# A change to a kernel

A Trainium2 kernel in Tile for eight cores. Each change is traced through the code before it is run; then its result is given, and at the end why.

## The inputs

From the reference program:

~~~python
D_MODEL = 2048
BATCH = 1
SEQ = 256
DEPTH = 1
CHUNK = 64
N_MEM = 256
MIX_WIDTH = D_MODEL
CONV_CH = MIX_WIDTH // 2
CONV_WIDTH = 31
SGU_CH = MIX_WIDTH - CONV_CH
SGU_GROUPS = 8
SGU_GROUP_DIM = SGU_CH // SGU_GROUPS
GMLP_CHUNK = 128
XA_HEADS = 4
XA_HEAD_DIM = D_MODEL // XA_HEADS
D_FF = 5632
MACARON_SCALE = 0.5
RMS_EPS = 1e-6
LN_EPS = 1e-5
kernel_name = "hybrid_conformer_conv_gmlp_macaron"
_drawn_inputs = setup_float32
def setup_float32(seed: int = 0) -> dict:
    key = jax.random.key(0)
    ks = jax.random.split(key, 32)
    L, D, F = DEPTH, D_MODEL, D_FF
    def nrm(k, shape, fan_in):
        return jax.random.normal(k, shape, jnp.float32) * (fan_in ** -0.5)
    def gain(k, shape):
        return 1.0 + 0.05 * jax.random.normal(k, shape, jnp.float32)
    def bias(k, shape, s=0.02):
        return s * jax.random.normal(k, shape, jnp.float32)
    return {
        "x": jax.random.normal(ks[0], (BATCH, SEQ, D), jnp.float32),
        "mem": jax.random.normal(ks[1], (BATCH, N_MEM, D), jnp.float32),
        "ffn1_norm": gain(ks[2], (L, D)),
        "ffn1_w_in": nrm(ks[3], (L, D, 2 * F), D),
        "ffn1_w_out": nrm(ks[4], (L, F, D), F),
        "mix_norm": gain(ks[5], (L, D)),
        "w_mix_in": nrm(ks[6], (L, D, 2 * CONV_CH + 2 * SGU_CH), D),
        "conv_w": nrm(ks[7], (L, CONV_WIDTH, CONV_CH), CONV_WIDTH),
        "conv_b": bias(ks[8], (L, CONV_CH)),
        "conv_ln_g": gain(ks[9], (L, CONV_CH)),
        "conv_ln_b": bias(ks[10], (L, CONV_CH)),
        "sgu_ln_g": gain(ks[11], (L, SGU_CH)),
        "sgu_ln_b": bias(ks[12], (L, SGU_CH)),
        "sgu_w": nrm(ks[13], (L, SGU_GROUPS, GMLP_CHUNK, GMLP_CHUNK), GMLP_CHUNK),
        "sgu_b": 1.0 + 0.1 * jax.random.normal(ks[14], (L, SGU_GROUPS, GMLP_CHUNK), jnp.float32),
        "out_norm_conv": gain(ks[15], (L, CONV_CH)),
        "out_norm_sgu": gain(ks[16], (L, SGU_CH)),
        "w_mix_out": nrm(ks[17], (L, MIX_WIDTH, D), MIX_WIDTH),
        "xattn_norm": gain(ks[18], (L, D)),
        "mem_norm": gain(ks[19], (L, D)),
        "w_q": nrm(ks[20], (L, D, D), D),
        "w_kv": nrm(ks[21], (L, D, 2 * D), D),
        "w_o": nrm(ks[22], (L, D, D), D),
        "ffn2_norm": gain(ks[23], (L, D)),
        "ffn2_w_in": nrm(ks[24], (L, D, 2 * F), D),
        "ffn2_w_out": nrm(ks[25], (L, F, D), F),
        "final_norm": gain(ks[26], (D,)),
    }
def setup_float32(seed=0):
    import zlib
    import numpy as np
    out = dict(_drawn_inputs(seed))
    spreads = {}
    factors = {'conv_b': 2.772,
     'conv_ln_b': 5.714,
     'sgu_ln_g': 3.541,
     'sgu_ln_b': 8.0,
     'xattn_norm': 8.0,
     'mem_norm': 8.0,
     'ffn2_norm': 3.941}
    for name, (base, spread) in spreads.items():
        noise = np.random.default_rng([zlib.crc32(name.encode()), seed]).standard_normal(out[name].shape)
        drawn = base * np.exp(spread * noise) if base else spread * noise
        out[name] = __import__('jax').numpy.asarray(drawn.astype(out[name].dtype))
    for name, factor in factors.items():
        out[name] = (out[name] * factor).astype(out[name].dtype)
    return out
def setup_inputs():
    return {k: jnp.asarray(v).astype(jnp.bfloat16) for k, v in setup_float32(0).items()}
~~~

## The kernel

This version passes the check below. Parts that the changes do not touch are left out, as marked.

~~~python
from contextlib import ExitStack, contextmanager
import concourse.bass as bass
import concourse.tile as tile
from concourse import mybir
from concourse.masks import make_identity
BF = mybir.dt.bfloat16
H = mybir.dt.float16
F32 = mybir.dt.float32
I32 = mybir.dt.int32
ALU = mybir.AluOpType
ACTF = mybir.ActivationFunctionType
AX = mybir.AxisListType
GROUPS = [list(range(8))]
ALL8 = ("core_a", "core_b", "hbm")
D = 2048
KT = 16
# ... lines 17 to 19 left out
def input_shard_spec():
    v = (None, ALL8)
    return {
# ... lines 23 to 35 left out
        "sgu_b": (None, ALL8, None),
        "out_norm_conv": v,
        "out_norm_sgu": v,
        "w_mix_out": (None, None, ALL8),
        "w_q": (None, None, ("core_a", "core_b")),
# ... lines 41 to 48 stand in the diff
        lat, pe, tmin = next(g)
        live.append([max(lat, tmin), prio, pe, g])
    t = 0.0
    while live:
        now = [x for x in live if x[0] <= t + 0.05]
# ... lines 54 to 64 stand in the diff
    nc = tc.nc
    V, A, G, T, S = nc.vector, nc.scalar, nc.gpsimd, nc.tensor, nc.sync
    ET = mybir.EngineType
    pid_s = S.partition_id()
    pid_v = V.partition_id()
    with ExitStack() as es:
        es.enter_context(nc.allow_non_contiguous_dma(reason="small vectors"))
        const = es.enter_context(tc.tile_pool(name="const", bufs=1))
        wpool = es.enter_context(tc.tile_pool(name="wpool", bufs=1))
        act = es.enter_context(tc.tile_pool(name="act", bufs=1))
        work = es.enter_context(tc.tile_pool(name="work", bufs=2))
# ... lines 76 to 92 stand in the diff
        S.dma_start(out=vec1[:], in_=ins["ffn1_norm"][0, :].rearrange("(k p) -> k p", p=128))
        xn_t = act.tile([128, 2, D], BF, name="xn", tag="natA")
        xn = [xn_t[:, 0, :], xn_t[:, 1, :]]
        load(xn[0], ins["x"][0, 0:128, :])
        idf = const.tile([128, 128], F32, name="idf")
        make_identity(nc, idf[:])
        idb = const.tile([128, 128], BF, name="idb")
        V.tensor_copy(out=idb[:], in_=idf[:])
        idh = const.tile([128, 128], H, name="idh")
        V.tensor_copy(out=idh[:], in_=idf[:])
        onesf = const.tile([128, 128], F32, name="onesf")
        V.memset(onesf[:], 1.0)
        onesb = const.tile([128, 128], BF, name="onesb")
# ... lines 106 to 108 left out
        vecs = const.tile([64, 128], BF, name="vecs")
        V.memset(vecs[:], 0.0)
        apad = const.tile([128, 30 + 256], H, name="apad")
        V.memset(apad[:, 0:30], 0.0)
        sel = const.tile([128, 64], F32, name="sel")
        V.tensor_copy(out=sel[:], in_=idf[:, bass.ds((pid_v % 2) * 64, 64)])
# ... lines 115 to 118 left out
        def ffn_loads(pre, w_in, w_out):
            wv = w_in[0].rearrange("(k p) f -> p k f", p=128)
            win, wout, todo = [], [], []
            def one_in(gu, c0, cn, off, kc):
                if len(win) <= kc:
                    win.append(wpool.tile([128, 8, 1408], BF, name=f"{pre}win{kc}", tag=f"win{kc}"))
                load(
                    win[kc][:, :, off : off + cn],
                    wv[:, kc * 8 : kc * 8 + 8, bass.ds(pid_s * FPC + (gu * 5632 + c0), cn)],
                )
            def one_out(k):
                kp = 128 if k < 5 else 64
                t = wpool.tile([128, D], BF, name=f"{pre}wout{k}", tag=f"wout{k}")
                if k == 5:
                    G.memset(t[64:128, :], 0.0)
                load(t[:kp, :], w_out[0, F0[k] : F0[k] + kp, :])
                wout.append(t)
            for (gu, c0, cn), off in zip(SEG, OFF):
                for kc in range(2):
                    todo.append(lambda gu=gu, c0=c0, cn=cn, off=off, kc=kc: one_in(gu, c0, cn, off, kc))
            for k in range(6):
                todo.append(lambda k=k: one_out(k))
            return win, wout, todo
        win1, wout1, todo = ffn_loads("f1", ins["ffn1_w_in"], ins["ffn1_w_out"])
        todo[0]()
        todo[1]()
        load(xn[1], ins["x"][0, 128:256, :])
# ... lines 146 to 148 left out
        for h in range(2):
            t = const.tile([128, 256], BF, name=f"xso{h}")
            S.dma_start(out=t[:], in_=ins["x"][0, h * 128 : (h + 1) * 128, bass.ds(pid_s * 256, 256)])
            xs_own.append(t)
        wmi = wpool.tile([128, KT, 4, 128], BF, name="wmi")
        wmiv = ins["w_mix_in"][0].rearrange("(k p) f -> p k f", p=128)
# ... lines 155 to 190 stand in the diff
            return vT[:, row[nm] + i : row[nm] + i + 1]
        def rpow(out, ss, scale, eps, n=1):
# ... lines 193 to 216 stand in the diff
            for nm, (shape, tag) in bufs.items():
                ex[nm] = act.tile(shape, H, name=nm, tag=tag)
            with tc.collective(
                replica_groups=GROUPS, shared_outs=[ex[n][:] for n in bufs], sems=len(bufs), stream=stream
            ) as c:
# ... lines 222 to 235 stand in the diff
        def off_g(f):
            return f * 128 if f < 2 else 640 + (f - 2) * 128
        def off_u(f):
            return 256 + f * 128 if f < 2 else 1024 + (f - 2) * 128
        def new_hid():
            hid = work.tile([128, 6, 128], H, name="hid")
            V.memset(hid[64:128, 5, :], 0.0)
            return hid
        def hid_evac(hid, f, gp, up, Rb):
            n = 128 if f < 5 else 64
            g = work.tile([128, 128], F32, name="ff_g", tag="w512", bufs=8)
            V.tensor_tensor(g[:n, :], gp, Rb[:n, :], ALU.mult)
            u = work.tile([128, 128], F32, name="ff_u", tag="w512", bufs=8)
            V.tensor_tensor(u[:n, :], up, Rb[:n, :], ALU.mult)
            th = work.tile([128, 128], F32, name="ff_th", tag="w512", bufs=8)
            A.activation(th[:n, :], g[:n, :], ACTF.Tanh, scale=0.5)
            V.tensor_tensor(u[:n, :], g[:n, :], u[:n, :], ALU.mult)
            V.scalar_tensor_tensor(hid[:n, f, :], th[:n, :], 1.0, u[:n, :], ALU.add, ALU.mult)
        def ffn_tile(win, xk, Rb, hid, f):
            ps = psA.tile([128, 2, 128], F32, name="ffps", tag="a")
            if f < 5:
                in_mm(win, xk, ps[:, 0, :], off_g(f))
                in_mm(win, xk, ps[:, 1, :], off_u(f))
                hid_evac(hid, f, ps[:, 0, :], ps[:, 1, :], Rb)
            else:
                in_mm(win, xk, ps[:, 0, :], 512)
                hid_evac(hid, f, ps[64:128, 0, :], ps[0:64, 0, :], Rb)
        def out_T(wout, hid, send, q):
            ps = psA.tile([128, 4, 128], F32, name="fops", tag="a")
            for c in range(4):
# ... lines 266 to 277 stand in the diff
            V.tensor_tensor(t1[:], r[:, 0:4, :], r[:, 4:8, :], ALU.add)
            t2 = work.tile([128, 2, 256], H, name="s8b", tag="w1k", bufs=5)
            V.tensor_tensor(t2[:], t1[:, 0:2, :], t1[:, 2:4, :], ALU.add)
            t3 = work.tile([128, 256], F32, name="s8c", tag="w1k", bufs=5)
            V.tensor_tensor(t3[:], t2[:, 0, :], t2[:, 1, :], ALU.add)
            return t3
        def x_pay(x, gname):
            pay = work.tile([128, 258], H, name="xpay", tag="pay", bufs=3)
            sq = work.tile([128, 2, 128], BF, name="xsq", tag="w512", bufs=8)
            A.activation(sq[:], x[:], ACTF.Square)
            for c in range(2):
                V.tensor_scalar(pay[:, c * 128 : c * 128 + 128], x[:, c, :], gcol(gname, c), None, ALU.mult)
            return pay, sq
        def x_send(pay, sq, nm):
# ... lines 292 to 299 stand in the diff
            V.tensor_reduce(out=st[:], in_=v, axis=AX.X, op=ALU.add)
            return st
        def bcast_rows(cols, n):
            dg = work.tile([128, 2, 128], F32, name="bdg", tag="w1k", bufs=5)
            for i in range(n):
                V.tensor_scalar(dg[:, i, :], idf[:], cols[:, i : i + 1], None, ALU.mult)
            ps = psB.tile([128, 2, 128], F32, name="bps", tag="s")
            T.matmul(ps[:, 0:n, :], onesf[:], dg[:, 0:n, :], start=True, stop=True)
            return ps
        def recv_x(nm):
            st = recv_stat(nm, 256, 1)
            r = work.tile([128, 1], F32, name="rx")
            rpow(r[:], st[:], 1.0 / D, RMS_EPS)
            e = ex[nm]
# ... lines 314 to 316 left out
        def rb_of(r):
            ps = bcast_rows(r, 1)
            Rb = work.tile([128, 128], F32, name="Rb")
            A.copy(Rb[:], ps[:, 0, :])
            return Rb
        x1, x2, x3, x3n, Rx, hid1, xres = {}, {}, {}, {}, {}, {}, {}
        xT = act.tile([128, KT, 256], H, name="xT", tag="xT")
        g1T = const.tile([128, 16], F32, name="g1T")
        gch = const.tile([128, 1], F32, name="gch")
        diag = const.tile([128, 31, 128], BF, name="diag")
# ... lines 327 to 333 stand in the diff
            r0 = 0
            for nm, src, n in [
                ("mem", ins["mem_norm"][0, :], 16),
                ("mix", ins["mix_norm"][0, :], 2),
                ("xattn", ins["xattn_norm"][0, :], 2),
                ("ffn2", ins["ffn2_norm"][0, :], 2),
                ("gconv", ins["out_norm_conv"][0, :], 1),
                ("gsgu", ins["out_norm_sgu"][0, :], 1),
            ]:
                G.dma_start(out=vecs[r0 : r0 + n, :], in_=src.rearrange("(k p) -> k p", p=128))
                row[nm] = r0
                r0 += n
            G.dma_start(out=vecs[r0 : r0 + 31, :], in_=ins["conv_w"][0, :, :])
            row["convw"] = r0
            def bload(nm, src, n):
                t = const.tile([128, n], BF, name=nm)
                G.dma_start(out=t[:], in_=src.partition_broadcast(128))
                w[nm] = t
            w["sw"] = const.tile([128, 128], BF, name="sw")
            G.dma_start(out=w["sw"][:], in_=ins["sgu_w"][0, 0, :, :])
            for nm, src in [("cb", ins["conv_b"][:, :]), ("sb", ins["sgu_b"][0, :, :])]:
                w[nm] = const.tile([128, 128], BF, name=nm)
                G.memset(w[nm][:], 0.0)
                G.dma_start(out=w[nm][0:1, :], in_=src)
            bload("clg", ins["conv_ln_g"][0, :], 128)
            bload("clb", ins["conv_ln_b"][0, :], 128)
            bload("slg", ins["sgu_ln_g"][0, :], 128)
            bload("slb", ins["sgu_ln_b"][0, :], 128)
            bload("gfin", ins["final_norm"][:], 256)
# ... lines 363 to 371 left out
        def residuals():
            for h in range(2):
                pt = psB.tile([128, 2, 128], BF, name="xrp", tag="s")
# ... lines 375 to 382 left out
        def ffn1():
            yield (0, 0.3, 0)
            pv1 = psB.tile([128, 16], BF, name="pv1", tag="s")
            T.transpose(pv1[:], vec1[:], idb[0:16, 0:16])
            V.tensor_copy(out=g1T[:], in_=pv1[:])
            rr = work.tile([128, 2], F32, name="xrr")
            for h in range(2):
                hid1[h] = new_hid()
            ps = {}
            def gates(h, fs):
                for f in fs:
                    ps[h, f] = psA.tile([128, 2, 128], F32, name="ffps", tag="a")
                    in_mm(win1, xk1(h), ps[h, f][:, 0, :], off_g(f))
            def ups(h, fs):
                for f in fs:
                    in_mm(win1, xk1(h), ps[h, f][:, 1, :], off_u(f))
                    hid_evac(hid1[h], f, ps[h, f][:, 0, :], ps[h, f][:, 1, :], Rx[h])
            transpose_g(xn[0], g1T, xT, 0)
            row_ss(xn[0], rr[:, 0:1])
            gates(0, (0, 1))
            transpose_g(xn[1], g1T, xT, 1)
            row_ss(xn[1], rr[:, 1:2])
            small_loads()
            gates(1, (0, 1))
            for h in range(2):
                Rx[h] = rb_of(rr[:, h : h + 1])
            ups(0, (0, 1))
            ups(1, (0, 1))
            gates(0, (2, 3, 4))
            for h in range(2):
                ffn_tile(win1, xk1(h), Rx[h], hid1[h], 5)
            late_consts()
            ups(0, (2, 3, 4))
            diags(0, 31)
            for h, f in ((1, 2), (1, 3), (1, 4)):
# ... lines 418 to 428 stand in the diff
        def chain(h, ready):
            yield (0, 0, ready)
            t3 = sum8(f"rs1_{h}")
            x = act.tile([128, 2, 128], F32, name=f"x1_{h}", tag=f"x{h}", bufs=2)
            V.scalar_tensor_tensor(x[:].rearrange("p c t -> p (c t)"), t3[:], 0.25, xres[h][:].rearrange("p c t -> p (c t)"), ALU.mult, ALU.add)
            x1[h] = x
            pay, sq = x_pay(x, "mix")
            yield (2.2, 0.1, 0)
            x_send(pay, sq, f"e2_{h}")
            yield (HOP + 0.8, 2.1, 0)
            xk, r = recv_x(f"e2_{h}")
            pg = psA.tile([128, 2, 128], F32, name="mig", tag="a")
            for b in (1, 0):
                for k in range(KT):
                    T.matmul(pg[:, b, :], wmi[:, k, b, :], xk(k), start=(k == 0), stop=(k == KT - 1))
            Rb = rb_of(r)
            t = work.tile([128, 2, 128], F32, name="mi_t", tag="w1k", bufs=5)
            V.tensor_tensor(t[:], pg[:], Rb[:].unsqueeze(1).to_broadcast([128, 2, 128]), ALU.mult)
            th = work.tile([128, 128], F32, name="mi_th", tag="w512", bufs=8)
            A.activation(th[:], t[:, 1, :], ACTF.Tanh, scale=0.5)
            V.scalar_tensor_tensor(apad[:, 30 + h * 128 : 30 + h * 128 + 128], th[:], 1.0, t[:, 0, :], ALU.add, ALU.mult)
            yield (0, 2.1, 0)
            pu = psA.tile([128, 2, 128], F32, name="miu", tag="a")
            for k in range(KT):
                T.matmul(pu[:, 0, :], xk(k), wmi[:, k, 3, :], start=(k == 0), stop=(k == KT - 1))
            for k in range(KT):
                T.matmul(pu[:, 1, :], wmi[:, k, 2, :], xk(k), start=(k == 0), stop=(k == KT - 1))
            st = work.tile([128, 4], F32, name="mi_st")
            vs = work.tile([128, 128], F32, name="mi_vs")
            A.activation(vs[:], pu[:, 0, :], ACTF.Gelu, scale=r[:], accum_out=st[:, 2:3])
            jk = work.tile([128, 128], F32, name="mi_jk", tag="w512", bufs=8)
            A.activation(jk[:], vs[:], ACTF.Square, accum_out=st[:, 3:4])
            us = work.tile([128, 128], F32, name="mi_us")
            V.tensor_tensor(us[:], pu[:, 1, :], Rb[:], ALU.mult)
            A.activation(us[:], us[:], ACTF.Gelu)
            yield (0.1, 2.1, 0)
            pc = psB.tile([128, 128], F32, name="cps", tag="s")
            T.matmul(pc[:], onesb[:], w["cb"][:], start=True, stop=False)
            for k in range(31):
                T.matmul(pc[:], apad[:, h * 128 + k : h * 128 + k + 128], diag[:, k, :], start=False, stop=(k == 30))
# ... lines 469 to 476 stand in the diff
            V.tensor_scalar(mv[:].rearrange("p a b -> p (a b)"), s4[:], 1.0 / 1024, None, ALU.mult)
            mu = mv[:, :, 0]
            var = work.tile([128, 2], F32, name="mm_var")
            V.tensor_tensor(var[:], mu, mu, ALU.mult)
            V.tensor_tensor(var[:], mv[:, :, 1], var[:], ALU.subtract)
            rs = work.tile([128, 2], F32, name="mm_rs")
            rpow(rs[:], var[:], 1.0, LN_EPS, 2)
            pay = work.tile([128, 260], H, name="ypay", tag="pay", bufs=3)
            vn = work.tile([128, 128], F32, name="mm_vn", tag="w512", bufs=8)
            V.tensor_scalar(vn[:], vs[:], mv[:, 1, 0:1], rs[:, 1:2], ALU.subtract, ALU.mult)
            V.tensor_tensor(vn[:], vn[:], w["slg"][:], ALU.mult)
            vb = work.tile([128, 128], H, name="mm_vb", tag="w512", bufs=8)
            V.tensor_tensor(vb[:], vn[:], w["slb"][:], ALU.add)
            yield (1.9, 0.2, 0)
            pm = psB.tile([128, 128], F32, name="mmps", tag="s")
            T.matmul(pm[:], onesb[:], w["sb"][:], start=True, stop=False)
            T.matmul(pm[:], vb[:], swT[:], start=False, stop=True)
            yb = work.tile([128, 128], F32, name="mm_yb", tag="w512", bufs=8)
            V.tensor_tensor(yb[:], pm[:], us[:], ALU.mult)
            sq = work.tile([128, 128], BF, name="mm_sq", tag="w512", bufs=8)
            A.activation(sq[:], yb[:], ACTF.Square)
            V.tensor_scalar(pay[:, 128:256], yb[:], gcol("gsgu", 0), None, ALU.mult)
            sst = work.tile([128, 2], F32, name="mm_ss")
            z = work.tile([128, 128], F32, name="mm_z", tag="w512", bufs=8)
            V.tensor_scalar(z[:], cs[:], mv[:, 0, 0:1], rs[:, 0:1], ALU.subtract, ALU.mult)
            V.tensor_tensor(z[:], z[:], w["clg"][:], ALU.mult)
            V.tensor_tensor(z[:], z[:], w["clb"][:], ALU.add)
            th = work.tile([128, 128], F32, name="mm_th", tag="w512", bufs=8)
            A.activation(th[:], z[:], ACTF.Tanh, scale=0.5)
            y2 = work.tile([128, 128], H, name="mm_y2", tag="w512", bufs=8)
            V.scalar_tensor_tensor(y2[:], th[:], 1.0, z[:], ALU.add, ALU.mult)
            jk = work.tile([128, 128], F32, name="mi_jk", tag="w512", bufs=8)
            A.activation(jk[:], y2[:], ACTF.Square, scale=0.5, accum_out=sst[:, 0:1])
            yield (1.6, 0.2, 0)
            pss = psB.tile([128, 1], F32, name="ssps", tag="s")
            T.matmul(pss[:], sq[:], onesb[:, 0:1], start=True, stop=True)
            pt = psB.tile([128, 128], H, name="mmpt", tag="s")
# ... lines 514 to 521 stand in the diff
            r = work.tile([128, 2], F32, name="mo_r")
            rpow(r[:], st[:], 1.0 / 1024, RMS_EPS, 2)
            ps = psA.tile([128, 2, 2, 128], F32, name="mops", tag="a")
# ... lines 525 to 531 stand in the diff
            t = work.tile([128, 2, 2, 128], F32, name="mo_t", tag="w2k")
            for c in range(2):
                V.tensor_tensor(t[:, c, :, :], ps[:, c, :, :], Rb[:], ALU.mult)
            x = act.tile([128, 2, 128], F32, name=f"x2_{h}", tag=f"x{h}", bufs=2)
            V.tensor_tensor(x[:], t[:, :, 0, :], t[:, :, 1, :], ALU.add)
            V.tensor_tensor(x[:], x[:], x1[h][:], ALU.add)
            x2[h] = x
            pay, sq = x_pay(x, "xattn")
            yield (2.6, 0.1, 0)
            x_send(pay, sq, f"e5_{h}")
            yield (HOP + 0.5, 2.2, 0)
            nm = f"e5_{h}"
            e = ex[nm]
            xq = work.tile([128, KT, 64], H, name="xq", tag="w2k")
            src = e[:, :, 0:256].rearrange("p r (j t) -> p r j t", j=2)
            for j in range(2):
                V.tensor_copy(out=xq[:].rearrange("p (r j) t -> p r j t", j=2)[:, :, j, :], in_=src[:, :, j, bass.ds((pid_v % 2) * 64, 64)])
            st = recv_stat(nm, 256, 1)
            psq = psA.tile([128, 4, 64], F32, name="atq", tag="a")
# ... lines 551 to 557 stand in the diff
            V.tensor_copy(out=qT[:], in_=psq[:])
            r = work.tile([64, 1], F32, name="at_r")
            rpow(r[:], ps1[:], 512.0 / D, 512.0 * RMS_EPS)
            yield (0.5, 0.4, 0)
            if "kown" not in w:
                w["kown"] = True
                h2 = (pid_v // 2) * 2
                V.tensor_copy(out=kown[:].rearrange("p (a b) m -> p a (b m)", a=2), in_=ex["ek"][:, bass.ds(h2, 2), :])
            pss = psB.tile([64, 256], F32, name="atps", tag="s")
            for dt in range(4):
                T.matmul(pss[:], qT[:, dt, :], kown[:, dt, :], start=(dt == 0), stop=(dt == 3))
# ... lines 569 to 571 left out
            V.tensor_scalar(nb[:], mx[:], r[:], -1.0, ALU.mult, ALU.mult)
            ee = work.tile([64, 256], F32, name="at_e", tag="w1k", bufs=5)
            sm = work.tile([64, 1], F32, name="at_sm")
            A.activation(ee[:], pss[:], ACTF.Exp, bias=nb[:], scale=r[:], accum_out=sm[:])
            rc = work.tile([64, 1], F32, name="at_rc")
            V.reciprocal(out=rc[:], in_=sm[:])
            P = work.tile([64, 256], H, name="at_P", tag="w512", bufs=8)
            V.tensor_scalar(P[:], ee[:], rc[:], None, ALU.mult)
            yield (2.2, 0.2, 0)
            pt = psB.tile([128, 2, 64], H, name="atpt", tag="s")
# ... lines 582 to 589 stand in the diff
            e = ex[f"e6_{h}"][:].rearrange("p (hh tq) (mt t) -> p hh tq mt t", tq=2, mt=2)
            ps = psA.tile([128, 2, 128], F32, name="aops", tag="a")
            for c in range(2):
                i = 0
                for hh in range(4):
                    for mt in range(2):
                        T.matmul(ps[:, c, :], Bt[:, hh * 2 + mt, c * 128 : c * 128 + 128], e[:, hh, :, mt, :], start=(i == 0), stop=(i == 7))
                        i += 1
            x = act.tile([128, 2, 128], F32, name=f"x3_{h}", tag=f"x{h}", bufs=2)
            V.tensor_tensor(x[:], ps[:], x2[h][:], ALU.add)
            x3[h] = x
            pay, sq = x_pay(x, "ffn2")
            yield (1.0, 0.2, 0)
            x_send(pay, sq, f"e7_{h}")
            pt = psB.tile([128, 2, 128], F32, name="x3p", tag="s")
            for c in range(2):
                T.transpose(pt[:, c, :], x[:, c, :], idf[:])
# ... lines 607 to 613 stand in the diff
                yield (0, 2.1 if f < 5 else 1.1, 0)
                if f == 0:
                    Rb2 = rb_of(r)
                ffn_tile(win2, xk, Rb2, hid, f)
            if h == 0:
                while not w.get("inB"):
# ... lines 620 to 630 stand in the diff
            V.scalar_tensor_tensor(x4[:], t3[:], 0.25, x3n[h][:], ALU.mult, ALU.add)
            pay = work.tile([128, 258], H, name="fpay", tag="pay", bufs=3)
            jk = work.tile([128, 256], BF, name="fjk", tag="w512", bufs=8)
# ... lines 634 to 641 stand in the diff
            rpow(r[:], st[:], 1.0 / D, RMS_EPS)
# ... lines 643 to 672 stand in the diff
                yield (1.0, 1.0, 0)
            vall = ex["ev"][:].rearrange("p r (d m) -> p r d m", d=2)
            for hh in range(4):
                ps = psA.tile([128, 2, 256], F32, name="Bps", tag="a")
                for mt in range(2):
                    i = 0
                    for R in (2 * hh, 2 * hh + 1):
                        for dt in range(2):
                            T.matmul(ps[:, mt, :], vall[:, R, dt, mt * 128 : mt * 128 + 128], w["wo"][:, R * 2 + dt, :], start=(i == 0), stop=(i == 3))
                            i += 1
                A.copy(Bt[:, hh * 2 : hh * 2 + 2, :], ps[:])
# ... lines 684 to 707 stand in the diff
                "rs1_1": ([128, 8, 256], "s1"),
                "e2_0": ([128, 8, 258], "s2"),
# ... lines 710 to 719 stand in the diff
                "e5_1": ([128, 8, 258], "s1"),
                "e7_0": ([128, 8, 258], "s2"),
                "e6_1": ([128, 8, 128], "u1"),
                "e7_1": ([128, 8, 258], "s3"),
            }),
# ... lines 725 to 732 left out
        def ensure(nm):
            while nm not in ex:
                if open_ctx:
                    open_ctx.pop().__exit__(None, None, None)
                stream, bufs = SCHED.pop(0)
                c = phase(stream, bufs)
                c.__enter__()
# ... lines 740 to 749 stand in the diff
~~~

## The check

Each version is built for the chip and then run in the instruction-level simulator with its race detector on. The run must end, and the outputs must be finite and agree with the reference within bounds. A version can fail by a data race, a semaphore race, a deadlock, NaN or inf, wrong values, a read of memory that it has not written, or a refusal by the build. The simulator fills memory that was never written with NaN and refuses most reads of bytes that still belong to an earlier tile. Tile gives a tile its slot at its first write; tiles of one tag take their slots in the order in which the code first writes them, while other ready work may be reordered; a deadlock over slots is found when the kernel is built.

## Change 1, to the kernel above

~~~diff
--- before.py
+++ after.py
@@ -41,8 +41,25 @@
         "w_o": (None, None, ALL8),
     }
 HOP, HOP3, HOP6 = 3.6, 2.0, 2.6
-DEPTH2 = 2
-T0 = 10.0
+BEHIND = {
+    "rs1_0": 3,
+    "rs1_1": 0,
+    "e2_0": 3,
+    "e2_1": 2,
+    "e3_0": 2,
+    "e3_1": 0,
+    "e4_0": 4,
+    "ek": 0,
+    "ev": 0,
+    "e5_0": 2,
+    "e4_1": 1,
+    "e6_0": 1,
+    "e5_1": 1,
+    "e7_0": 4,
+    "e6_1": 0,
+    "e7_1": 20,
+}
+T0, TK, TV = 10.0, 17.0, 21.0
 def run_steps(threads):
     live = []
     for prio, g in threads:
@@ -54,11 +71,13 @@
         if not now:
             t = min(x[0] for x in live)
             continue
-        x = min(now, key=lambda z: (z[1], z[0]))
-        t += x[2]
+        x = min(now, key=lambda z: (0 if z[2] < 0.25 else z[1], z[0]))
+        print("STEP %.1f prio %d pe %.1f" % (t, x[1], x[2])); t += x[2]
         try:
-            lat, pe, tmin = next(x[3])
+            lat, pe, tmin, *prio = next(x[3])
             x[0], x[2] = max(t + lat, tmin), pe
+            if prio:
+                x[1] = prio[0]
         except StopIteration:
             live.remove(x)
 def kernel(tc, ins, outs):
@@ -76,17 +95,19 @@
         psA = es.enter_context(tc.tile_pool(name="psA", bufs=5, space=bass.MemoryType.PSUM))
         psB = es.enter_context(tc.tile_pool(name="psB", bufs=3, space=bass.MemoryType.PSUM))
         loads = []
-        depth = [3]
+        depth = [2]
         queue = []
+        gate = [None]
+        def after(i, on, why):
+            tc.add_manual_dep(
+                i.ins, on.ins.name, mybir.DependencyInfo(mybir.DependencyClass.Sync, mybir.DependencyReason.DATA), reason=why
+            )
         def load(out, in_):
             i = S.dma_start(out=out, in_=in_)
-            if len(loads) >= depth[0]:
-                tc.add_manual_dep(
-                    i.ins,
-                    loads[-depth[0]].ins.name,
-                    mybir.DependencyInfo(mybir.DependencyClass.Sync, mybir.DependencyReason.DATA),
-                    reason="pace loads",
-                )
+            if gate[0] is not None:
+                after(i, gate[0], "behind a send")
+            elif len(loads) >= depth[0]:
+                after(i, loads[-depth[0]], "pace loads")
             loads.append(i)
             return i
         vec1 = const.tile([16, 128], BF, name="vec1")
@@ -155,36 +176,34 @@
         for b in (1, 0, 2, 3):
             load(wmi[:, :, b, :], wmiv[:, :, bass.ds(pid_s * 128 + b * 1024, 128)])
         wkvv = ins["w_kv"][0].rearrange("(k p) f -> p k f", p=128)
-        def load_mem():
-            t = act.tile([128, 2, D], BF, name="memn", tag="natA")
-            for h in range(2):
-                load(t[:, h, :], ins["mem"][0, h * 128 : (h + 1) * 128, :])
-            return [t[:, 0, :], t[:, 1, :]]
-        def load_16(v, tag, nm):
-            t = wpool.tile([128, KT, 256], BF, name=nm, tag=tag)
+        def get(nm, shape, tag, dt=BF):
+            if nm not in w:
+                w[nm] = wpool.tile(shape, dt, name=nm, tag=tag)
+            return w[nm]
+        def q_mem(h):
+            if "memn" not in w:
+                w["memn"] = act.tile([128, 2, D], BF, name="memn", tag="natA")
+            load(w["memn"][:, h, :], ins["mem"][0, h * 128 : (h + 1) * 128, :])
+        def q_16(nm, tag, v, c):
+            load(get(nm, [128, KT, 256], tag)[:, c * 8 : c * 8 + 8, :], v[:, c * 8 : c * 8 + 8, :])
+        def q_mo(b):
+            v = ins["w_mix_out"][0].rearrange("(k p) f -> p k f", p=128)
+            load(get(f"wmo{b}", [128, 8, 256], f"wout{4+b}")[:], v[:, b * 8 : b * 8 + 8, :])
+        def q_q(c):
+            wqv = ins["w_q"][0].rearrange("(k p) f -> p k f", p=128)
+            load(get(f"wq{c}", [128, 4, 512], f"wout{c}")[:], wqv[:, c * 4 : c * 4 + 4, :])
+        wov = ins["w_o"][0].rearrange("(k p) f -> p k f", p=128)
+        w = {}
+        def two(fn, *a):
             for c in range(2):
-                load(t[:, c * 8 : c * 8 + 8, :], v[:, c * 8 : c * 8 + 8, :])
-            return t
-        def load_kv(b):
-            return load_16(wkvv[:, :, bass.ds(pid_s * 256 + b * 2048, 256)], f"wk{b}", f"wkv{b}")
-        def load_wo():
-            return load_16(ins["w_o"][0].rearrange("(k p) f -> p k f", p=128), "wk0", "wo")
-        def load_mo():
-            v = ins["w_mix_out"][0].rearrange("(k p) f -> p k f", p=128)
-            r = []
-            for b in range(2):
-                t = wpool.tile([128, 8, 256], BF, name=f"wmo{b}", tag=f"wout{4+b}")
-                load(t[:], v[:, b * 8 : b * 8 + 8, :])
-                r.append(t)
-            return r
-        def load_q():
-            wqv = ins["w_q"][0].rearrange("(k p) f -> p k f", p=128)
-            r = []
-            for c in range(4):
-                t = wpool.tile([128, 4, 512], BF, name=f"wq{c}", tag=f"wout{c}")
-                load(t[:], wqv[:, c * 4 : c * 4 + 4, :])
-                r.append(t)
-            return r
+                queue.append(lambda c=c: fn(*a, c))
+        two(q_mem)
+        two(q_16, "wk", "wk0", wkvv[:, :, bass.ds(pid_s * 256, 256)])
+        two(q_16, "wv", "wk1", wkvv[:, :, bass.ds(pid_s * 256 + 2048, 256)])
+        two(q_mo)
+        for c in range(4):
+            queue.append(lambda c=c: q_q(c))
+        two(q_16, "wo", "wk0", wov)
         vT = const.tile([128, 64], F32, name="vT")
         row = {}
         def gcol(nm, i):
@@ -193,24 +212,27 @@
             p = ss.shape[0]
             V.tensor_scalar(out, ss, scale, eps, ALU.mult, ALU.add)
             G.tensor_tensor(out, out, mhalf[0:p, 0:n], ALU.pow)
+        def transpose_q(src, gT, dst, h, q):
+            pt = psB.tile([128, 4, 128], BF, name="npt", tag="s")
+            for j in range(4):
+                T.transpose(pt[:, j, :], src[:, (q * 4 + j) * 128 : (q * 4 + j + 1) * 128], idb[:])
+            if q % 2 == 0:
+                gb = gT[:, q * 4 : q * 4 + 4].unsqueeze(2).to_broadcast([128, 4, 128])
+                V.tensor_tensor(dst[:, q * 4 : q * 4 + 4, h * 128 : (h + 1) * 128], pt[:], gb, ALU.mult)
+            else:
+                for j in range(4):
+                    k = q * 4 + j
+                    A.activation(dst[:, k, h * 128 : (h + 1) * 128], pt[:, j, :], ACTF.Copy, scale=gT[:, k : k + 1])
         def transpose_g(src, gT, dst, h):
             for q in range(4):
-                pt = psB.tile([128, 4, 128], BF, name="npt", tag="s")
-                for j in range(4):
-                    T.transpose(pt[:, j, :], src[:, (q * 4 + j) * 128 : (q * 4 + j + 1) * 128], idb[:])
-                if q % 2 == 0:
-                    gb = gT[:, q * 4 : q * 4 + 4].unsqueeze(2).to_broadcast([128, 4, 128])
-                    V.tensor_tensor(dst[:, q * 4 : q * 4 + 4, h * 128 : (h + 1) * 128], pt[:], gb, ALU.mult)
-                else:
-                    for j in range(4):
-                        k = q * 4 + j
-                        A.activation(dst[:, k, h * 128 : (h + 1) * 128], pt[:, j, :], ACTF.Copy, scale=gT[:, k : k + 1])
+                transpose_q(src, gT, dst, h, q)
         def row_ss(src, r):
             jk = work.tile([128, D], BF, name="nxs", tag="big")
             ss = work.tile([128, 1], F32, name="nss")
             A.activation(jk[:], src, ACTF.Square, accum_out=ss[:])
             rpow(r, ss[:], 1.0 / D, RMS_EPS)
         ex, sem = {}, {}
+        sent = set()
         cur = [None]
         @contextmanager
         def phase(stream, bufs):
@@ -222,14 +244,21 @@
                 sem.update(zip(bufs, c.sems))
                 cur[0] = c
                 yield
-        def gather(nm, src):
-            ensure(nm)
-            inc = cur[0].remote_dma_broadcast_einops(ex[nm][:].bitcast(I32), src.bitcast(I32), remote_sem=sem[nm], repeat="R p f -> S p R f")
+        def send(nm, src, last, pattern):
+            print("SEND", nm); ensure(nm)
+            inc = cur[0].remote_dma_broadcast_einops(ex[nm][:].bitcast(I32), src.bitcast(I32), remote_sem=sem[nm], **pattern)
             cur[0].wait_inc(sem[nm], inc, acquire=[ex[nm][:]])
-        def a2a(nm, src):
-            ensure(nm)
-            inc = cur[0].remote_dma_broadcast_einops(ex[nm][:].bitcast(I32), src.bitcast(I32), remote_sem=sem[nm], rearrange="R p S f -> S p R f")
-            cur[0].wait_inc(sem[nm], inc, acquire=[ex[nm][:]])
+            sent.add(nm)
+            gate[0] = last
+            for i in range(min(BEHIND.get(nm, 0), len(queue))):
+                if i == 4:
+                    gate[0] = None
+                queue.pop(0)()
+            gate[0] = None
+        def gather(nm, src, last):
+            send(nm, src, last, {"repeat": "R p f -> S p R f"})
+        def a2a(nm, src, last):
+            send(nm, src, last, {"rearrange": "R p S f -> S p R f"})
         def in_mm(win, xk, ps, off):
             for k in range(KT):
                 T.matmul(ps, win[k // 8][:, k % 8, off : off + 128], xk(k), start=(k == 0), stop=(k == KT - 1))
@@ -266,12 +295,12 @@
                 ct = q * 4 + c
                 for k in range(6):
                     T.matmul(ps[:, c, :], wout[k][:, ct * 128 : ct * 128 + 128], hid[:, k, :], start=(k == 0), stop=(k == 5))
-            A.copy(send[:, q * 4 : q * 4 + 4, :], ps[:])
+            return A.copy(send[:, q * 4 : q * 4 + 4, :], ps[:])
         def out_N(wout, hid, send, q):
             ps = psA.tile([128, 512], F32, name="fops2", tag="a")
             for k in range(6):
                 T.matmul(ps[:], hid[:, k, :], wout[k][:, q * 512 : q * 512 + 512], start=(k == 0), stop=(k == 5))
-            A.copy(send[:, q * 512 : q * 512 + 512], ps[:])
+            return A.copy(send[:, q * 512 : q * 512 + 512], ps[:])
         def sum8(nm):
             r = ex[nm]
             t1 = work.tile([128, 4, 256], H, name="s8a", tag="w2k")
@@ -292,8 +321,8 @@
             ps = psB.tile([128, 1], F32, name="ssps", tag="s")
             for c in range(2):
                 T.matmul(ps[:], sq[:, c, :], onesb[:, 0:1], start=(c == 0), stop=(c == 1))
-            V.tensor_copy(out=pay[:, 256:258].bitcast(F32), in_=ps[:])
-            gather(nm, pay[:])
+            last = V.tensor_copy(out=pay[:, 256:258].bitcast(F32), in_=ps[:])
+            gather(nm, pay[:], last)
         def recv_stat(nm, c0, n):
             st = work.tile([128, n], F32, name=f"rst{n}")
             v = ex[nm][:, :, c0 : c0 + 2 * n].bitcast(F32).rearrange("p r s -> p s r")
@@ -327,7 +356,6 @@
         swT = const.tile([128, 128], BF, name="swT")
         kown = const.tile([128, 4, 256], H, name="kown")
         Bt = const.tile([128, 8, 256], H, name="Bt")
-        w = {}
         def xk1(h):
             return lambda k: xT[:, k, h * 128 : (h + 1) * 128]
         def small_loads():
@@ -418,11 +446,11 @@
                 ffn_tile(win1, xk1(h), Rx[h], hid1[h], f)
             residuals()
             for h in range(2):
-                send = work.tile([128, 16, 128], H, name="rs_send", tag="big")
+                snd = work.tile([128, 16, 128], H, name="rs_send", tag="big")
                 for q in range(4):
                     yield (0, 1.6, 0)
-                    out_T(wout1, hid1[h], send, q)
-                a2a(f"rs1_{h}", send[:].rearrange("p (s c) t -> p s (c t)", s=8))
+                    last = out_T(wout1, hid1[h], snd, q)
+                a2a(f"rs1_{h}", snd[:].rearrange("p (s c) t -> p s (c t)", s=8), last)
             w["ffn1"] = True
             yield (0, 0, 0)
         mixst = {}
@@ -469,8 +497,10 @@
             cs = work.tile([128, 128], F32, name="mi_cs")
             A.activation(cs[:], pc[:], ACTF.Identity, accum_out=st[:, 0:1])
             jk2 = work.tile([128, 128], F32, name="mi_jk", tag="w512", bufs=8)
-            A.activation(jk2[:], cs[:], ACTF.Square, accum_out=st[:, 1:2])
-            gather(f"e3_{h}", st[:].bitcast(H))
+            last = A.activation(jk2[:], cs[:], ACTF.Square, accum_out=st[:, 1:2])
+            while h == 1 and not w.get("ev_sent"):
+                yield (0.3, 0, 0)
+            gather(f"e3_{h}", st[:].bitcast(H), last)
             yield (HOP3 + 0.8, 0, 0)
             s4 = recv_stat(f"e3_{h}", 0, 4)
             mv = work.tile([128, 2, 2], F32, name="mm_mv")
@@ -514,8 +544,8 @@
             T.transpose(pt[:], y2[:], idh[:])
             V.tensor_scalar(pay[:, 0:128], pt[:], gch[:], None, ALU.mult)
             V.tensor_copy(out=sst[:, 1:2], in_=pss[:])
-            V.tensor_copy(out=pay[:, 256:260].bitcast(F32), in_=sst[:])
-            gather(f"e4_{h}", pay[:])
+            last = V.tensor_copy(out=pay[:, 256:260].bitcast(F32), in_=sst[:])
+            gather(f"e4_{h}", pay[:], last)
             yield (HOP + 0.3, 2.1, 0)
             e = ex[f"e4_{h}"]
             st = recv_stat(f"e4_{h}", 256, 2)
@@ -525,7 +555,7 @@
             for c in range(2):
                 for b in range(2):
                     for R in range(8):
-                        T.matmul(ps[:, c, b, :], w["wmo"][b][:, R, c * 128 : c * 128 + 128], e[:, R, b * 128 : b * 128 + 128], start=(R == 0), stop=(R == 7))
+                        T.matmul(ps[:, c, b, :], w[f"wmo{b}"][:, R, c * 128 : c * 128 + 128], e[:, R, b * 128 : b * 128 + 128], start=(R == 0), stop=(R == 7))
             pb = bcast_rows(r, 2)
             Rb = work.tile([128, 2, 128], F32, name="mo_Rb", tag="w1k", bufs=5)
             A.copy(Rb[:], pb[:])
@@ -551,7 +581,7 @@
             for dt in range(4):
                 for k in range(KT):
                     w["q%d" % h] = True
-                    T.matmul(psq[:, dt, :], w["wq"][k // 4][:, k % 4, dt * 128 : dt * 128 + 128], xq[:, k, :], start=(k == 0), stop=(k == KT - 1))
+                    T.matmul(psq[:, dt, :], w[f"wq{k // 4}"][:, k % 4, dt * 128 : dt * 128 + 128], xq[:, k, :], start=(k == 0), stop=(k == KT - 1))
             ps1 = psB.tile([64, 1], F32, name="atp1", tag="s")
             T.matmul(ps1[:], sel[:], st[:], start=True, stop=True)
             qT = work.tile([128, 4, 64], H, name="qT", tag="w512", bufs=8)
@@ -582,8 +612,8 @@
             for mt in range(2):
                 T.transpose(pt[:, mt, :], P[:, mt * 128 : mt * 128 + 128], idh[0:64, 0:64])
             pay = work.tile([128, 128], H, name="ppay", tag="pay", bufs=3)
-            V.tensor_copy(out=pay[:], in_=pt[:].rearrange("p a b -> p (a b)"))
-            gather(f"e6_{h}", pay[:])
+            last = V.tensor_copy(out=pay[:], in_=pt[:].rearrange("p a b -> p (a b)"))
+            gather(f"e6_{h}", pay[:], last)
             yield (HOP6 + 0.3, 1.1, 0)
             while not w.get("B"):
                 yield (1.0, 0, 0)
@@ -607,7 +637,7 @@
             t = act.tile([128, 256], F32, name=f"x3n_{h}")
             A.copy(t[:], pt[:].rearrange("p c t -> p (c t)"))
             x3n[h] = t
-            yield (HOP + 0.3, 0.1, 0)
+            yield (HOP + 0.3, 0.1, 0, 5 + h)
             xk, r = recv_x(f"e7_{h}")
             hid = new_hid()
             for f in (0, 1, 5, 2, 3, 4):
@@ -620,11 +650,11 @@
                     yield (0.5, 0, 0)
             else:
                 w["inB"] = True
-            send = work.tile([128, D], H, name="rs_send", tag="big")
+            snd = work.tile([128, D], H, name="rs_send", tag="big")
             for q in range(4):
                 yield (0.2, 1.6, 0)
-                out_N(wout2, hid, send, q)
-            a2a(f"rs2_{h}", send[:].rearrange("p (s c) -> p s c", s=8))
+                last = out_N(wout2, hid, snd, q)
+            a2a(f"rs2_{h}", snd[:].rearrange("p (s c) -> p s c", s=8), last)
             yield (HOP + 0.5, 0, 0)
             t3 = sum8(f"rs2_{h}")
             x4 = work.tile([128, 256], F32, name="x4", tag="w1k", bufs=5)
@@ -634,8 +664,8 @@
             ss = work.tile([128, 1], F32, name="fss")
             A.activation(jk[:], x4[:], ACTF.Square, accum_out=ss[:])
             V.tensor_tensor(pay[:, 0:256], x4[:], w["gfin"][:], ALU.mult)
-            V.tensor_copy(out=pay[:, 256:258].bitcast(F32), in_=ss[:])
-            gather(f"e9_{h}", pay[:])
+            last = V.tensor_copy(out=pay[:, 256:258].bitcast(F32), in_=ss[:])
+            gather(f"e9_{h}", pay[:], last)
             yield (HOP + 2.0, 0, 0)
             st = recv_stat(f"e9_{h}", 256, 1)
             r = work.tile([128, 1], F32, name="fr")
@@ -643,30 +673,36 @@
             o = work.tile([128, 8, 256], BF, name="fo", tag="big")
             V.tensor_scalar(o[:], ex[f"e9_{h}"][:, :, 0:256], r[:], None, ALU.mult)
             S.dma_start(out=outs[0][0, h * 128 : (h + 1) * 128, :], in_=o[:].rearrange("p r c -> p (r c)"))
-        def kv_mm(wk_, ps, dt):
-            for k in range(KT):
+        def kv_mm(wk_, ps, dt, c):
+            for k in range(c * 8, c * 8 + 8):
                 T.matmul(ps[:, dt, :], wk_[:, k, dt * 128 : dt * 128 + 128], w["memT"][:, k, :], start=(k == 0), stop=(k == KT - 1))
         def memory():
-            yield (0, 2.2, 15)
+            yield (0, 0.3, 12)
             w["memT"] = act.tile([128, KT, 256], H, name="memT", tag="xT")
             rm = work.tile([128, 2], F32, name="mrr")
             for h in range(2):
-                transpose_g(w["memn"][h], vT[:, row["mem"] : row["mem"] + 16], w["memT"], h)
-                row_ss(w["memn"][h], rm[:, h : h + 1])
-            pb = bcast_rows(rm, 2)
-            Rm = work.tile([128, 256], F32, name="Rm", tag="Rm", bufs=1)
-            A.copy(Rm[:], pb[:].rearrange("p a t -> p (a t)"))
+                for q in range(4):
+                    transpose_q(w["memn"][:, h, :], vT[:, row["mem"] : row["mem"] + 16], w["memT"], h, q)
+                    yield (0.5, 0.3, 0)
             for b, nm in ((0, "ek"), (1, "ev")):
                 ps = psA.tile([128, 2, 256], F32, name="kvps", tag="a")
                 for dt in range(2):
-                    yield (0, 2.1, 0)
-                    kv_mm(w["wk"] if b == 0 else w["wv"], ps, dt)
+                    for c in range(2):
+                        yield (0, 1.05, TK if b == 0 else TV)
+                        if b == 0 and c == 0:
+                            row_ss(w["memn"][:, dt, :], rm[:, dt : dt + 1])
+                        kv_mm(w["wk"] if b == 0 else w["wv"], ps, dt, c)
+                if b == 0:
+                    yield (0, 0.5, 0)
+                    pb = bcast_rows(rm, 2)
+                    Rm = work.tile([128, 256], F32, name="Rm", tag="Rm", bufs=1)
+                    A.copy(Rm[:], pb[:].rearrange("p a t -> p (a t)"))
                 t = work.tile([128, 2, 256], H, name="kvt")
-                V.tensor_tensor(t[:], ps[:], Rm[:].unsqueeze(1).to_broadcast([128, 2, 256]), ALU.mult)
+                w[nm + "l"] = V.tensor_tensor(t[:], ps[:], Rm[:].unsqueeze(1).to_broadcast([128, 2, 256]), ALU.mult)
                 w[nm] = t
-                if b == 0:
-                    w["wo"] = load_wo()
-            w["kv_done"] = True
+            while "e4_0" not in sent:
+                yield (0.3, 0, 0)
+            ensure("ek")
         def make_B():
             yield (0, 1.0, 41)
             while not w.get("ev_sent"):
@@ -684,24 +720,6 @@
                 if hh < 3:
                     yield (0, 1.0, 0)
             w["B"] = True
-        def loader():
-            yield (0, 0, 1)
-            depth[0] = DEPTH2
-            w["memn"] = load_mem()
-            w["wk"] = load_kv(0)
-            w["wv"] = load_kv(1)
-            while not w.get("ffn1"):
-                yield (0.5, 0, 0)
-            w["wmo"] = load_mo()
-            w["wq"] = load_q()
-            while "wo" not in w:
-                yield (0.5, 0, 0)
-            for f in todo2[0:8]:
-                f()
-            while not w.get("q1"):
-                yield (0.5, 0, 0)
-            for f in todo2[8:]:
-                f()
         SCHED = [
             ("p1", {
                 "rs1_0": ([128, 8, 256], "s0"),
@@ -710,10 +728,10 @@
                 "e2_1": ([128, 8, 258], "s3"),
                 "e3_0": ([128, 8, 8], "t0"),
                 "e4_0": ([128, 8, 260], "s4"),
-                "e3_1": ([128, 8, 8], "t1"),
             }),
             ("kv", {"ek": ([128, 8, 512], "natA"), "ev": ([128, 8, 512], "xT")}),
             ("p2", {
+                "e3_1": ([128, 8, 8], "t1"),
                 "e5_0": ([128, 8, 258], "s5"),
                 "e4_1": ([128, 8, 260], "s0"),
                 "e6_0": ([128, 8, 128], "u0"),
@@ -740,10 +758,11 @@
                 open_ctx.append(c)
                 if stream == "kv":
                     for n in ("ek", "ev"):
-                        gather(n, w[n][:].rearrange("p d m -> p (d m)"))
+                        gather(n, w[n][:].rearrange("p d m -> p (d m)"), w[n + "l"])
                     w["ev_sent"] = True
         win2, wout2, todo2 = ffn_loads("f2", ins["ffn2_w_in"], ins["ffn2_w_out"])
+        queue += todo2
         ensure("rs1_0")
         with tc.manual_schedule():
-            run_steps([(3, ffn1()), (0, chain(0, T0)), (1, chain(1, T0 + 6.6)), (4, memory()), (4, make_B()), (2, loader())])
+            run_steps([(3, ffn1()), (0, chain(0, T0)), (2, chain(1, T0 + 6.6)), (1, memory()), (4, make_B())] )
             open_ctx.pop().__exit__(None, None, None)
~~~

### Trace

1. The diff in order.
- `BEHIND`, `T0, TK, TV`: how many queued loads follow each send, and start times.
- `run_steps`: steps under 0.25 go first; a fourth yield value changes priority; prints.
- `load`/`after`: a load waits on `gate[0]` or on the load two back.
- `get`, `q_mem`, `q_16`, `q_mo`, `q_q`, `two`: loads become queue entries; tags natA, wk0, wk1, wout0 to wout5.
- `transpose_q`: split out of `transpose_g`.
- `send`: remote broadcast, `wait_inc`, then pops.
- `last`: the payload's final writer is returned or kept.
- `chain`: e3_1 waits for `ev_sent`; `w["wmo"]`, `w["wq"]` become `w[f"wmo{b}"]`, `w[f"wq{k // 4}"]`.
- `memory`: eight transpose steps, half-K matmul steps, then `ensure("ek")`.
- `loader` is removed, with its `ffn1`, `wo` and `q1` guards.
- `SCHED`: e3_1 moves from p1 to p2. `queue += todo2` is added.

2. Queue contents: memn 2, wk 2, wv 2, wmo 2, wq 4, wo 2, which is 14, then `todo2`. The definition of `SEG` is left out. Offsets 0, 256, 512, 640 and 1024 of a 1408-column tile, with the removed `todo2[0:8]` and `todo2[8:]`, fit four segments times two `kc`, so eight input loads and then six `one_out`.

3. Names first. `w["memn"]` and `w["wk"]`: rs1_0 pops three (memn twice, wk half 0) and e2_0 pops three (wk half 1, wv twice). `two(fn, *a)` calls `fn(*a, c)`, matching `q_16(nm, tag, v, c)`. `w["ekl"]` and `w["evl"]` are set in `memory` before `ensure("ek")`. `w = {}` moved up before `get` runs. These close.

4. The step clock, by hand. ffn1 runs its body at 0.3, sends rs1_0 at 6.7 and rs1_1 at 13.1. Chain 0 starts at 11.5 and sends e2_0 at 13.8. Memory transposes at 13.4, 14.2, 15.0, 15.8, 16.6, 17.4 and 18.2, with the last at 22.8. Chain 1 reads rs1_1 at 16.6, after its send. Chain 1 sends e2_1 at 20.4 and pops wmo0 and wmo1 into wout4 and wout5; the ffn1 `out_T` readers were written by 13.1, so this handoff closes.

5. e3_0 is sent at 24.9 (pops wq0, wq1). Memory's K matmuls run at 26.25, 27.3, 28.35 and 29.4, and V's at 30.95, 32.2, 33.25 and about 34.5. Chain 0 sends e4_0 at about 33.45 and pops wq2, wq3 and both halves of wo. Does wo take tag wk0 before wk's last reader? That reader was written at 29.4, so no.

6. Does `ensure("ek")` close p1 with a send missing? By 34.5, rs1_0, rs1_1, e2_0, e2_1, e3_0 and e4_0 are all sent. ek takes natA and ev takes xT, and the readers of memn and memT are already written. The p1 close is in order.

7. Does p2 take s3 (e7_1) before chain 1 reads e2_1? Chain 1 reads at 36.6, then 38.7; chain 0 runs `mops` at 40.8. Chain 1 reaches 42.9, finds `ev_sent` set, and `gather(f"e3_{h}"...)` opens p2. The s0, s1, s2 and s3 readers are all written by then, and chain 0's e5_0 at 44.0 comes after. The move of e3_1 is consistent.

8. The `todo2` loads. e5_0 at 44.0 pops inputs 0 and 1. make_B runs from 43.9 to 47.0. e4_1 at about 50.5 pops input 2, and e6_0 at 53.6 pops input 3. Chain 1's `mops` runs at 56.5; chain 0's x3 at 57.6. e7_0 goes out at 58.8 and pops inputs 4 to 7. e5_1 goes out at 59.2 and pops one more, entry 8: `one_out(0)`.

9. What slot does that take? `t = wpool.tile([128, D], BF, name=f"{pre}wout{k}", tag=f"wout{k}")` with k = 0 uses tag wout0 in a `bufs=1` pool. The current owner is wq0, from `q_q(0)`. Who still reads wq0? Chain 1's `T.matmul(psq[:, dt, :], w[f"wq{k // 4}"][:, k % 4, ...])` comes after `yield (HOP + 0.5, 2.2, 0)`, ready at 63.3 and written at about 65.5. So the first write of f2wout0 stands in the code about six clock units before the last readers of wq0.

10. Does another order of those two sends avoid it? With e5_1 first the counts 2 + 1 + 1 + 1 + 4 still reach nine before e6_1, and e7_0 would have to fall after 65.5 to help. The removed block held exactly this handoff: `while not w.get("q1")` before `todo2[8:]`. `w["q%d" % h] = True` is still set, but nothing reads it.

11. Does the queue entry close into a cycle? The load needs the wout0 slot, whose release needs every accessor of wq0, chain 1's q matmuls among them. Those matmuls are traced later, inside `tc.manual_schedule()`, which holds the written order. If the writer of f2wout0 has to be placed before later work, its slot never frees: the load waits for matmuls that wait behind it. If only the sync queue holds, nothing printed between 59.2 and 65.5 puts work that chain 1 needs on that queue, and the matmuls could pass. Which of the two applies rests on the manual schedule's treatment of a slot wait, and no printed line settles it.

12. Remaining places. e7_1 pops the remaining five `one_out`; wq1 to wq3 have been read by then, and chain 0 waits for `inB` before `out_N`, so `wout2` has six entries. `G.memset` on rows 64 to 127 still precedes the sixth load. `i == 4` clears the gate, and the next load falls to `loads[-2]`, an earlier load on the same queue, so no backward edge forms. kvps holds one of five psA slots across yields, and its evacuation needs only memory's own steps. The gated edges point from a load to an earlier payload writer, which also closes.

13. Weighing: data, names, phases and the natA, xT, wk0 and wout4/5 handoffs hold. One handoff is out of order by about six units, far beyond rounding in the clock: f2wout0 asks for the slot of wq0 before chain 1's reads of wq0 are written, with its guard deleted. Data would not be corrupted, since the slot waits for release. The likely failure is a deadlock over slots when the kernel is built. A pass would rest on the matmuls being allowed past the waiting load.

Verdict before the run: it deadlocks (chance of passing: 40 in 100).

### Result

The version passed the check.

## Why change 1 passed

A near version read memory that it had not written, or went out of bounds:

~~~text
concourse.bass_interp.WorkerFailure: Worker process crashed during simulation: 1 (exit code 1), 2 (exit code 1), 3 (exit code 1), 4 (exit code 1), 5 (exit code 1), 6 (exit code 1), 7 (exit code 1), 8 (exit code 1)
Worker 1 raised RuntimeError: Attempt to read data for sbuf tensor f2win0_1627 (id: 189) accessed memory that's potentially conflicting with
- f1win0_142 (line 143, id: 17)
(The other workers' errors are in this exception's `raised`,
~~~

From that version to this one (the hunks that bear on the fault; 8 others are left out):

~~~diff
--- before.py
+++ after.py
@@ -56,6 +56,6 @@
     "e6_0": 1,
     "e5_1": 1,
-    "e7_0": 1,
-    "e6_1": 1,
+    "e7_0": 4,
+    "e6_1": 0,
     "e7_1": 20,
 }
@@ -75,6 +75,8 @@
         print("STEP %.1f prio %d pe %.1f" % (t, x[1], x[2])); t += x[2]
         try:
-            lat, pe, tmin = next(x[3])
+            lat, pe, tmin, *prio = next(x[3])
             x[0], x[2] = max(t + lat, tmin), pe
+            if prio:
+                x[1] = prio[0]
         except StopIteration:
             live.remove(x)
@@ -631,5 +638,5 @@
             A.copy(t[:], pt[:].rearrange("p c t -> p (c t)"))
             x3n[h] = t
-            yield (HOP + 0.3, 0.1, 0)
+            yield (HOP + 0.3, 0.1, 0, 5 + h)
             xk, r = recv_x(f"e7_{h}")
             hid = new_hid()
~~~

The place most easily broken is FFN2's input weights. A load exists in the program only when a send pops it from `queue`, and nothing in `ffn_tile(win2, xk, Rb2, hid, f)` checks that it was popped. Tile can order a read only behind a write already in the code.

The 14 entries ahead of `todo2` are used up by e4_0 (3+0+3+2+2+0+4). Chain 0 must then see eight input loads. e5_0, e4_1 and e6_0 pop 2+1+1 = 4, and `"e7_0": 4` adds the rest inside `x_send(pay, sq, f"e7_{h}")`, ahead of every `win2` read in the same generator. e4_1 precedes e7_0 by the step clock, not by a guard. Chain 1 reads `win2` only after `"e7_1": 20`.

The near version had `"e7_0": 1`. With e5_1 counted, six loads were popped, and a seventh only at e6_1. The even entries write `f2win0`, which the message names, and entries 0, 2 and 4 were among the six, so the missing piece is entry 6. `SEG` is not printed; it is likely the segment that f = 2 to 4 read through `off_u` from column 1024. `f2win0` had its slot, but those bytes were still `f1win0`'s, as the message says. The deciding rule comes from the message and the stated check: the simulator refuses most reads of bytes still belonging to an earlier tile. `yield (HOP + 0.3, 0.1, 0, 5 + h)` also delays those reads but guarantees nothing.

On a chip. No chip run of this version is shown, and a pass in the simulator leaves that open.

The trace in hindsight. No step compared the eight input loads with chain 0's `win2` reads. Step 8 counted the pops, and step 12 checked only that `wout2` has six entries. Adding 2+1+1 before e7_0 to its own 4 would have shown that the reads are covered exactly.

Steps 11 and 13 went wrong on `tag=f"wout{k}"`. The count was right: `one_out(0)` is popped before chain 1 reads `wq0`, and the passing version has that order. But a cycle needs chain 1's matmuls to depend on the waiting load. The load sits on the sync queue and the matmuls on TensorE. Step 11 itself found no printed sync work between 59.2 and 65.5 that chain 1 needs, then assumed that order in the code alone might block another engine. The run shows that the build found no deadlock.

Step 2 lists five read offsets, which alone do not give four segments; its count rests on the removed `todo2[0:8]`, which supports four segments with two loads each.

Step 9 misses a step of the clock. Chain 0's f = 0 tile starts at 62.8, before chain 1 is ready at 63.3, so the q matmuls are written at about 67.1, eight units after the load and not six. The order is the same.

To carry over. When weight loads are popped from a queue by other events, count the pops that stand in the code before each first read of every piece of the tile. Before calling a late slot release a deadlock, show that the releasing reads depend on the waiting load.
